# A change to a kernel

A Trainium2 kernel in raw Bass. Each change is traced through the code before it is run; then its result is given, and at the end why.

## The inputs

From the reference program:

~~~python
D_MODEL = 1024
BATCH = 1
SEQ = 1024
DEPTH = 1
PLE_DIM = 256
MIX_WIDTH = D_MODEL
POOL_WIDTH = MIX_WIDTH // 2
POOL_WINDOWS = (2, 4, 8, 16)
N_POOL_GROUPS = len(POOL_WINDOWS)
POOL_GROUP = POOL_WIDTH // N_POOL_GROUPS
HEAD_DIM = 64
ATTN_WIDTH = MIX_WIDTH - POOL_WIDTH
N_Q_HEADS = ATTN_WIDTH // HEAD_DIM
N_KV_HEADS = 2
GQA_GROUP = N_Q_HEADS // N_KV_HEADS
KV_WIDTH = N_KV_HEADS * HEAD_DIM
IN_WIDTH = POOL_WIDTH + ATTN_WIDTH + 2 * KV_WIDTH
WINDOW = 128
BLOCK = 128
D_FF = 4 * D_MODEL
LN_EPS = 1e-5
DEEPNORM_ALPHA = (2 * DEPTH) ** 0.25
DEEPNORM_BETA = (8 * DEPTH) ** -0.25
NEG_INF = -1e30
CHUNK = 64
N_PREV_CHUNKS = 8
BAND = (N_PREV_CHUNKS + 1) * CHUNK
H_A = 8
H_B = 8
W_A = H_A * HEAD_DIM
W_B = H_B * HEAD_DIM
W_MIX = W_A + W_B
W_IN = 3 * W_MIX
REL_CLIP = 128
SB_BLOCK = 128
D_FF_2 = 2816
CONV_WIDTH = 3
N_MOD = 6
EPS = 1e-6
_drawn_inputs = setup_inputs
def setup_inputs(seed=0):
    out = dict(first_inputs(seed))
    for name, value in second_inputs(seed + 1).items():
        if name != "x":
            out[name + "_2"] = value
    return out
def setup_inputs(seed=0):
    import zlib
    import numpy as np
    out = dict(_drawn_inputs(seed))
    spreads = {}
    factors = {'attn_sinks': 8.0, 'ln1_b': 2.676, 'b_ple_gate': 8.0, 'conv_b_2': 5.569}
    for name, (base, spread) in spreads.items():
        noise = np.random.default_rng([zlib.crc32(name.encode()), seed]).standard_normal(out[name].shape)
        drawn = base * np.exp(spread * noise) if base else spread * noise
        out[name] = __import__('jax').numpy.asarray(drawn.astype(out[name].dtype))
    for name, factor in factors.items():
        out[name] = (out[name] * factor).astype(out[name].dtype)
    return out
~~~

## The kernel

This version passes the check below. Parts that the changes do not touch are left out, as marked.

~~~python
import concourse.bass as bass
from concourse import mybir
from contextlib import ExitStack
F32 = mybir.dt.float32
F32R = mybir.dt.float32r
I32 = mybir.dt.int32
ALU = mybir.AluOpType
ACT = mybir.ActivationFunctionType
ds = bass.ds
P = 128
D = 1024
S = 1024
KT = D // P
RT = S // P
HB = 512
# ... lines 16 to 18 left out
QSCALE = 0.125
DFF = 4096
DFF2 = 2816
W1 = 2
WA = 5
# ... lines 24 to 36 left out
    table, unit, tile, chunk, loads = {}, 0, 0, 0, [0, 0]
    for name, n, units in SEGMENTS:
        rows, at = [], list(loads)
# ... lines 40 to 45 left out
        per = [at[0] - loads[0], at[1] - loads[1]]
# ... lines 47 to 53 left out
SEG = stream_table()
class Chain:
    def __init__(self, eng, sem):
        self.eng, self.sem, self.base, self.n, self.at = eng, sem, 0, 0, None
    def enter(self, i, per):
        self.base += self.n
        self.at, self.per, self.n = i, per, 0
    def leave(self, times):
        assert self.n == self.per, (self.n, self.per)
        self.base, self.at, self.n = self.base + times * self.per, None, 0
    def link(self, ins):
        ins.then_inc(self.sem, 1)
        self.n += 1
        if self.at is None:
            self.eng.wait_ge(self.sem, self.base + self.n)
        else:
# ... lines 70 to 77 stand in the diff
    out = out[0]
    ctx = ExitStack()
    with ctx:
        ctx.enter_context(nc.allow_non_contiguous_dma("per-feature vectors go to partitions"))
        def sem(name):
            return ctx.enter_context(nc.semaphore(name))
# ... lines 84 to 88 left out
        def place(name, shape, dt, at):
            return nc.alloc_sbuf_tensor_at(name, shape, dt, offset=at)
        KB = 1024
        R_T = region(64 * KB)
        R_A = region(32 * KB)
        R_H = region(32 * KB)
        R_M = region(32 * KB)
        R_S = region(20 * KB)
        R_W = region(10 * KB)
        R_B = region(26 * KB)
# ... lines 99 to 103 left out
        actT_hi = place("actT_hi", [P, KT, S], F32R, R_T)
        actT_lo = place("actT_lo", [P, KT, S], F32R, R_T + 32 * KB)
        acc = place("acc", [P, RT, D], F32, R_A)
        ypool = place("ypool", [P, 4, S], F32, R_A)
        o1 = place("o1", [P, RT, HB], F32, R_A + 16 * KB)
        hid_hi = place("hid_hi", [P, 4, S], F32R, R_H)
        hid_lo = place("hid_lo", [P, 4, S], F32R, R_H + 16 * KB)
        rows2 = place("rows2", [P, RT, D], F32, R_H)
# ... lines 112 to 124 stand in the diff
        evac = place("evac", [P, 2, S], F32, R_B)
        row_a = place("row_a", [P, D], F32, R_B + 8 * KB)
# ... lines 127 to 140 left out
        prob1 = place("prob1", [P, 2, 2 * P], F32, R_B + 8 * KB)
        pT1_hi = place("pT1_hi", [P, 2, 2 * P], F32R, R_B + 10 * KB)
        pT1_lo = place("pT1_lo", [P, 2, 2 * P], F32R, R_B + 12 * KB)
        NA = WA * P
        prob2 = place("prob2", [P, 2, NA], F32, R_B)
        pT2_hi = place("pT2_hi", [P, 2, NA], F32R, R_B + 5 * KB)
        pT2_lo = place("pT2_lo", [P, 2, NA], F32R, R_B + 10 * KB)
        bias2 = place("bias2", [P, 2, NA], F32, R_B + 15 * KB)
        bias_up = place("bias_up", [P, 2, NA], F32, R_B + 20 * KB)
        logit = place("logit", [P, 3, HB], F32, R_B)
# ... lines 151 to 159 left out
        ident = small("ident", [P, P])
# ... lines 161 to 192 left out
        wcnt_i = small("wcnt_i", [P, 16], I32)
# ... lines 194 to 199 stand in the diff
        w_ready = sem("w_ready")
        tile_done = sem("tile_done")
        m_rows = sem("m_rows")
        t_free = sem("t_free")
        x_used = sem("x_used")
        m_free = sem("m_free")
# ... lines 206 to 211 stand in the diff
        setup = sem("setup")
# ... lines 213 to 220 left out
        v_done = sem("v_done")
        s_done = sem("s_done")
        nm_ready = sem("nm_ready")
        p_ready = sem("p_ready")
        pt_done = sem("pt_done")
        pt_hi_s = sem("pt_hi_s")
        pt_lo_s = sem("pt_lo_s")
        pv_done = sem("pv_done")
# ... lines 229 to 238 left out
        o_done = sem("o_done")
# ... lines 240 to 262 left out
        bias_rdy = sem("bias_rdy")
        b_s = sem("b_s")
        b_l = sem("b_l")
# ... lines 266 to 273 left out
        b_pv = sem("b_pv")
# ... lines 275 to 279 left out
        TILE = {n: SEG[n]["tile"] for n in SEG}
        CH = {n: SEG[n]["chunk"] for n in SEG}
        UN = {n: SEG[n]["unit"] for n in SEG}
# ... lines 283 to 287 left out
        BSTEPS = [(hh, hf, kt) for hh in range(2) for hf in range(2) for kt in range(4 * hf + 3, -1, -1)]
        NB = len(BSTEPS)
# ... lines 290 to 295 stand in the diff
            w_in_t = w_in.rearrange("(k p) n -> p k n", p=P)
# ... lines 297 to 299 left out
            in2_t = w_in2.rearrange("(k p) n -> p k n", p=P)
            up_t = w_up.rearrange("(k p) n -> p k n", p=P)
            def raw_k(slot, a, b):
                return raw[:, slot, a * P:b * P].rearrange("p (k n) -> p k n", n=P)
# ... lines 304 to 329 left out
            with sp.Fori(0, SEG["ff"]["n"]) as i:
                for c, (u, slot, _, _) in enumerate(SEG["ff"]["rows"]):
# ... lines 332 to 334 left out
                    else:
                        sp.dma_start(raw[:, slot, 0:D], w_ff2[ds((i * 4 + (c - 4)) * P, P), :]).then_inc(raw_in[slot], 16)
            with sp.Fori(0, SEG["gate"]["n"]) as i:
                for c, (u, slot, _, _) in enumerate(SEG["gate"]["rows"]):
# ... lines 339 to 350 stand in the diff
            def up_units(name, i, i0):
                nh = sum(r_[0] == "S" for r_ in SEG[name]["rows"]) // 2
                for c, (u, slot, _, _) in enumerate(SEG[name]["rows"]):
                    room(name, None if isinstance(i, int) else i, c)
                    if u == "S":
                        col = i * (4 * P) + ((c // 2) * P + (c % 2) * DFF2 + i0 * 4 * P)
# ... lines 357 to 364 left out
        def _(pool):
# ... lines 366 to 404 left out
            def split(name, i, c):
                seg = SEG[name]
                u, slot, load, t = seg["rows"][c]
                g, size = UN[name] + c, (10 * P if name == "gate" else 8 * P)
                at = 0 if i is None else i
                def val(per, base):
                    return base if i is None else at * per + base
                pool.wait_ge(raw_in[slot], val(seg["per"][slot], load))
                if u == "M":
# ... lines 414 to 428 stand in the diff
                src = raw[:, slot, 0:size]
                nk = size // P
                pool.tensor_tensor(hi.rearrange("p (k n) -> p k n", n=P), src.rearrange("p (k n) -> p k n", n=P),
                                   ones[:, :].unsqueeze(1).to_broadcast([P, nk, P]), ALU.mult).then_inc(split_hi, 1)
# ... lines 433 to 438 stand in the diff
                else:
                    with pool.Fori(0, SEG[name]["n"]) as i:
# ... lines 441 to 443 left out
        def _(pe):
            pe.wait_ge(consts, 1)
            def passes(out_ap, a_hi, a_lo, b_hi, b_lo, start, stop, check=False):
                pe.matmul(out_ap, a_hi, b_hi, start=start, stop=False, skip_group_check=check)
                pe.matmul(out_ap, a_hi, b_lo, start=False, stop=False, skip_group_check=check)
                return pe.matmul(out_ap, a_lo, b_hi, start=False, stop=stop, skip_group_check=check)
# ... lines 450 to 466 left out
            def tile(i, per_u, u, per_t, t, rows=None):
                pe.wait_ge(w_ready, i * per_u + (u + 1))
                if not isinstance(i, int) or t + per_t * i >= 2:
                    pe.wait_ge(t_free, i * per_t + (t - 1))
                if rows is not None:
                    pe.wait_ge(m_free, i * 8 + rows)
                tile_mm(t % 2).then_inc(tile_done, 1)
# ... lines 474 to 489 left out
            def pool_mix(g):
# ... lines 491 to 494 left out
                for half in range(2):
                    last = passes(pt[:, half, :], pwr_hi[:, g, :], pwr_lo[:, g, :],
# ... lines 497 to 531 stand in the diff
                        last = passes(pt[:, hh, qt * 64:(qt + 1) * 64], pT_hi[:, s % 2, j * P:(j + 1) * P],
                                      pT_lo[:, s % 2, j * P:(j + 1) * P], v_hi[:, kt, 64 * hh:64 * hh + 64],
# ... lines 534 to 542 stand in the diff
                outputs(15)
            pe.wait_ge(tp_lo, TPJ["x"] + 16)
            for t in range(6):
                tile(0, 0, t, 0, t)
                if t == 5:
# ... lines 548 to 561 stand in the diff
                    pe.wait_ge(w_ready, u + 4 * c + 4)
                    for r in range(RT):
# ... lines 564 to 628 left out
                gate_back(i, 1)
# ... lines 630 to 640 stand in the diff
                    if hh:
                        pe.wait_ge(bias_cp, i * 4 + (2 * pp + hh))
                    for c0 in range(0, NA, HB):
                        c1 = min(c0 + HB, NA)
# ... lines 645 to 660 stand in the diff
                    hh, hf, kt = BSTEPS[s]
# ... lines 662 to 669 stand in the diff
                    _, n, co = bcols(hf, kt)
# ... lines 671 to 674 left out
                    last = pe.matmul(o, tri[:, which, :], sp_lo[:, s % 2, 0:n], start=False, stop=True,
                                     skip_group_check=True)
                    if sm is not None:
                        last.then_inc(sm, 1)
# ... lines 679 to 684 stand in the diff
                        last = passes(pt[:, hh, qt * 64:(qt + 1) * 64], wt_hi[:, s % 2, j * P:(j + 1) * P],
                                      wt_lo[:, s % 2, j * P:(j + 1) * P], v_hi[:, kt, 64 * hh:64 * hh + 64],
                                      v_lo[:, kt, 64 * hh:64 * hh + 64], s % 12 == 0 and j == 0, False, True)
                    last.then_inc(b_pv, 1)
                scores(0)
# ... lines 690 to 695 stand in the diff
                            sums_of(s - 2, 1, None)
                    if 1 <= s <= NB:
                        at(b_sp, s)
# ... lines 699 to 712 stand in the diff
            pe.wait_ge(gb_rows, 2)
# ... lines 714 to 732 left out
        def _(act):
# ... lines 734 to 769 left out
            def tile_out(i, per, t, buf, func=ACT.Copy, **kw):
                act.wait_ge(tile_done, i * per + (t + 1))
                if not isinstance(i, int) or t + per * i >= 2:
                    act.wait_ge(x_used, i * per + (t - 1))
                act.activation(buf[:, t % 2, :], pd[:, t % 2, :], func, **kw).then_inc(t_free, 1)
# ... lines 775 to 777 left out
            for t in range(5):
                tile_out(0, 0, t, evac_att)
                if t:
                    act.wait_ge(pool_mm, t)
# ... lines 782 to 788 stand in the diff
                    act.activation(prob[:, s % 2, 0:n], prob[:, s % 2, 0:n], ACT.Exp, bias=nmx[:, s:s + 1],
                                   accum_out=den[:, s:s + 1]).then_inc(p_ready, 1)
                def parts(s):
                    n = (min(s % 8, W - 1) + 1) * P
# ... lines 793 to 813 stand in the diff
            for g in range(4):
                act.activation(actT_hi[:, g, :], ypool[:, g, :], ACT.Copy).then_inc(yp_hi, 1)
# ... lines 816 to 854 left out
            def row_squares(n0):
# ... lines 856 to 858 left out
                act.wait_ge(sq_done, n0 + RT)
                act.activation(rms[:, 0:8], ssq[:, 0:8], ACT.Sqrt, bias=eps[:, 1:2], scale=1.0 / D)\
                    .then_inc(ss_done, 1)
# ... lines 862 to 890 stand in the diff
                    if s < NB:
                        n = cols(s)
# ... lines 893 to 899 stand in the diff
                        act.activation(logit[:, (s - 2) % 3, 0:n], logit[:, (s - 2) % 3, 0:n], ACT.Exp)\
                            .then_inc(b_w, 1)
                    if s < NB:
                        n = cols(s)
                        at(b_t, s + 1)
                        act.activation(soft[:, s % 2, 0:n], soft[:, s % 2, 0:n], ACT.Exp).then_inc(b_exp, 1)
# ... lines 906 to 917 stand in the diff
# ... lines 918 to 959 left out
        def _(dve):
            ch = Chain(dve, vchain)
            link = ch.link
            def split(hi, lo, src, sem_):
                link(dve.tensor_copy(hi, src))
                dve.tensor_tensor(lo, src, hi.bitcast(F32), ALU.subtract).then_inc(sem_, 1)
# ... lines 966 to 990 left out
            for g in range(4):
# ... lines 992 to 1005 left out
                dve.sem_inc(x_used, 1)
                if g:
# ... lines 1008 to 1027 stand in the diff
                    if sinks is None:
                        dve.tensor_scalar(nmx[:, s:s + 1], mx[:, s:s + 1], -1.0, None, ALU.mult)\
                            .then_inc(nm_ready, 1)
                    else:
                        h = sinks + 4 * (s // 8)
                        dve.tensor_scalar(nmx[:, s:s + 1], mx[:, s:s + 1], sink[:, h:h + 1], -1.0,
                                          ALU.max, ALU.mult).then_inc(nm_ready, 1)
# ... lines 1035 to 1047 stand in the diff
                    link(dve.tensor_tensor(den[:, :], den[:, :], sden[:, :], ALU.add))
                link(dve.reciprocal(rinv[:, :], den[:, :]))
                for hh in range(2):
                    last = dve.tensor_tensor(o_out(hh), pt[:, hh, :].rearrange("p (r c) -> p r c", c=64),
# ... lines 1052 to 1062 stand in the diff
                    .then_inc(yp_lo, 1)
# ... lines 1064 to 1162 left out
            def scaled_rows(n, rd):
                dve.wait_ge(ss_done, n)
                link(dve.reciprocal(rinv[:, 0:8], rms[:, 0:8]))
                for r in range(RT):
                    last = dve.tensor_scalar(rows2[:, r, :], acc[:, r, :], rinv[:, r:r + 1], None, ALU.mult)
# ... lines 1168 to 1196 stand in the diff
                    return n, co, kt >= 4 * hf, 2 + (hh * 2 + hf) % 2
                for s in range(NB + 2):
                    if s >= 2:
                        n, co, onto, bank = geo(s - 2)
                        lg = logit[:, (s - 2) % 3, 0:n]
                        at(b_c, s - 1)
                        ins = dve.tensor_tensor(lg, lg, pt[:, bank, co:co + n], ALU.subtract)
                        if onto:
                            link(ins)
                            ins = dve.tensor_tensor(lg[:, 0:P], lg[:, 0:P], drop[:, :], ALU.add)
# ... lines 1207 to 1221 left out
                    if s >= 2:
                        z = s - 2
# ... lines 1224 to 1240 stand in the diff
                col = 16 + n if n < 8 else 40 + n - 8
# ... lines 1242 to 1251 left out
            def gated_row(r, row_gate, gt, mf, sem_wait):
                sem_wait()
                dve.wait_ge(m_free, mf)
# ... lines 1255 to 1260 stand in the diff
                    gated_row(r, row_a, gated1, 8 * ch_ + r, lambda: dve.wait_ge(m_rows, 8 * ch_ + r + 1))
# ... lines 1262 to 1266 left out
            def up_tiles(name, i, nh):
                for j in range(nh):
                    dve.wait_ge(x_used, i * 8 + (TILE[name] + 2 * j))
                    for v in range(2):
# ... lines 1271 to 1278 left out
                        ins = dve.scalar_tensor_tensor(out=y[:, 2:S], in0=u[:, 0:S - 2], scalar=cw[:, 0, ds(f, 1)],
# ... lines 1280 to 1330 left out
~~~

## The check

Each version is built for the chip and then run in the instruction-level simulator with its race detector on. The run must end, and the outputs must be finite and agree with the reference within bounds. A version can fail by a data race, a semaphore race, a deadlock, NaN or inf, wrong values, a read of memory that it has not written, or a refusal by the build. The simulator fills memory that was never written with NaN and refuses most reads of bytes that still belong to an earlier tile.

## Change 1, to the kernel above

~~~diff
--- before.py
+++ after.py
@@ -70,8 +70,7 @@
             self.eng.wait_ge(self.sem, self.at * self.per + (self.base + self.n))
 def build(nc, x, p, w_in, w_pool, pool_scale, attn_sinks, w_out, ln1_g, ln1_b, w_ff1, w_ff2,
           ln2_g, ln2_b, w_ple, w_ple_gate, b_ple_gate, c_2, w_ada_2, b_ada_2, w_in_2, rel_rev,
-          g_a_2, g_b_2, w_out_2, w_up_2, conv_w_2, conv_b_2, w_down_2, final_g_2, out,
-          stop=99):
+          g_a_2, g_b_2, w_out_2, w_up_2, conv_w_2, conv_b_2, w_down_2, final_g_2, out):
     x, p, w_in, w_pool, w_out = x[0], p[0, 0], w_in[0], w_pool[0], w_out[0]
     w_ff1, w_ff2, w_ple, w_ple_gate = w_ff1[0], w_ff2[0], w_ple[0], w_ple_gate[0]
     w_ada, w_in2, w_out2, w_up, w_down = w_ada_2[0], w_in_2[0], w_out_2[0], w_up_2[0], w_down_2[0]
@@ -112,13 +111,16 @@
         p_rows = place("p_rows", [P, RT, 256], F32, R_H + 8 * KB)
         mv_hi = place("mv_hi", [P, 4, D], F32R, R_M)
         mv_lo = place("mv_lo", [P, 4, D], F32R, R_M + 16 * KB)
-        q_hi = place("q_hi", [P, S], F32R, R_M)
-        q_lo = place("q_lo", [P, S], F32R, R_M + 4 * KB)
-        k_hi = place("k_hi", [P, S], F32R, R_M + 8 * KB)
-        k_lo = place("k_lo", [P, S], F32R, R_M + 12 * KB)
-        v_hi = place("v_hi", [P, RT, P], F32R, R_M + 16 * KB)
-        v_lo = place("v_lo", [P, RT, P], F32R, R_M + 20 * KB)
+        def qkv_set(name, q_at, kv_at):
+            return dict(
+                q=(place(f"q_hi{name}", [P, S], F32R, q_at), place(f"q_lo{name}", [P, S], F32R, q_at + 4 * KB)),
+                k=(place(f"k_hi{name}", [P, S], F32R, kv_at), place(f"k_lo{name}", [P, S], F32R, kv_at + 4 * KB)),
+                v=(place(f"v_hi{name}", [P, RT, P], F32R, kv_at + 8 * KB),
+                   place(f"v_lo{name}", [P, RT, P], F32R, kv_at + 12 * KB)))
+        att1 = [qkv_set("1a", R_M, R_H + 8 * KB), qkv_set("1b", R_H + 24 * KB, R_H + 8 * KB)]
+        att2 = [qkv_set("2a", R_M, R_M + 8 * KB), qkv_set("2b", R_A, R_A + 8 * KB)]
         evac_att = place("evac_att", [P, 2, S], F32, R_M + 24 * KB)
+        v_cols = place("v_cols", [P, S], F32, R_A + 24 * KB)
         st_hi = place("st_hi", [P, 2, 10, P], F32R, R_S)
         st_lo = place("st_lo", [P, 2, 10, P], F32R, R_S + 10 * KB)
         raw = place("raw", [P, 2, 10 * P], F32, R_W)
@@ -194,6 +196,8 @@
         assert top[0] <= nc.sbuf_usable_end, top[0]
         pd = ctx.enter_context(nc.psum_tensor("pd", [P, 2, 2 * HB], F32))
         pt = ctx.enter_context(nc.psum_tensor("pt", [P, 4, HB], F32))
+        x_mid = nc.dram_tensor("x_mid", [S, D], F32).ap()
+        ptT = pt[:, 2:4, :].rearrange("p a b -> p (a b)")
         ext = nc.dram_tensor("rel_ext", [8, 768], F32)
         raw_in = [sem("raw_in0"), sem("raw_in1")]
         split_hi = sem("split_hi")
@@ -206,6 +210,11 @@
         tp_done = sem("tp_done")
         tp_hi = sem("tp_hi")
         tp_lo = sem("tp_lo")
+        jb_done = sem("jb_done")
+        jb_hi = sem("jb_hi")
+        jb_lo = sem("jb_lo")
+        mid_out = sem("mid_out")
+        mid_in = sem("mid_in")
         x_in = sem("x_in")
         x_back = [sem(f"x_back{r}") for r in range(RT)]
         consts = sem("consts")
@@ -290,6 +299,25 @@
         def bcols(hf, kt):
             q0 = max(kt * P, hf * HB)
             return q0, (hf + 1) * HB - q0, q0 - hf * HB
+        JOBS1 = [("Q", 0), ("Q", 1)]
+        JOBS2 = [("V", 0), ("V", 1), ("Q", 0), ("Q", 1), ("K", 0), ("K", 1), ("T", 0), ("T", 1)]
+        NJ1, NJ2, NL2 = len(JOBS1), len(JOBS2), 6
+        def job_plan(jobs, before, steps, total):
+            work = [(e, kind, half, k) for e, (kind, half) in enumerate(jobs) if kind != "T" for k in range(KT)]
+            parts = [[] for _ in range(total)]
+            rest = work[before:]
+            for g, w in enumerate(rest):
+                parts[g * steps // len(rest)].append(w)
+            for e, (kind, half) in enumerate(jobs):
+                if kind == "T":
+                    parts[total - 2 + half].append((e, kind, half, KT - 1))
+            return work[:before], parts
+        PLAN1 = job_plan(JOBS1, 0, 14, 16)
+        PLAN_A = job_plan(JOBS2, KT, 14, 16)
+        PLAN_B = job_plan(JOBS2, 0, 21, NB)
+        PLAN_ALONE = job_plan(JOBS2, 0, 14, 16)
+        def ended(part):
+            return [(e, kind, half) for e, kind, half, k in part if k == KT - 1]
         block = ctx.enter_context(nc.Block())
         @block.sync
         def _(sp):
@@ -339,12 +367,16 @@
                     room("gate", i, c)
                     sp.dma_start(raw_k(slot, 0, 8), gate_t[:, :, ds((i * 2 + c) * P, P)]).then_inc(raw_in[slot], 16)
                     sp.dma_start(raw_k(slot, 8, 10), ple_t[:, :, ds((i * 2 + c) * P, P)]).then_inc(raw_in[slot], 16)
+            sp.wait_ge(x_used, TILE["in2a"])
+            for r in range(RT):
+                sp.dma_start(x_mid[r * P:(r + 1) * P, :], acc[:, r, :]).then_inc(mid_out, 16)
             for name, base in (("in2a", 0), ("in2b", 1536)):
                 with sp.Fori(0, SEG[name]["n"]) as i:
                     for c, (u, slot, _, _) in enumerate(SEG[name]["rows"]):
+                        col = i * (2 * P) + (base + (c // 3) * P + (c + 2) % 3 * 512)
+                        unit = in2_t[:, :, ds(col, P)]
                         room(name, i, c)
-                        col = i * (2 * P) + (base + (c // 3) * P + (c % 3) * 512)
-                        sp.dma_start(raw_k(slot, 0, 8), in2_t[:, :, ds(col, P)]).then_inc(raw_in[slot], 16)
+                        sp.dma_start(raw_k(slot, 0, 8), unit).then_inc(raw_in[slot], 16)
             for c, (u, slot, _, _) in enumerate(SEG["out2"]["rows"]):
                 room("out2", None, c)
                 sp.dma_start(raw[:, slot, 0:D], w_out2[c * P:(c + 1) * P, :]).then_inc(raw_in[slot], 16)
@@ -414,15 +446,20 @@
                     m = c - sum(r_[0] != "M" for r_ in seg["rows"])
                     j, ch = m % 4, CH[name] + m // 4
                     if name == "out" and m == 0:
-                        pool.wait_ge(pv_done, 64)
+                        pool.wait_ge(s_done, 48)
                     if name == "out2" and m == 0:
-                        pool.wait_ge(b_pv, 4 * NB)
+                        pool.wait_ge(b_pv, 3 * NB)
                     if j == 0 and ch > 0:
                         pool.wait_ge(m_rows, val(8, 8 * ch))
                     hi, lo = mv_hi[:, j, :], mv_lo[:, j, :]
                 else:
                     T = TILE[name] + t
-                    if i is not None or T >= 2:
+                    if name in ("in2a", "in2b"):
+                        w = T - TILE["in2a"] - 2
+                        pool.wait_ge(jb_done, val(2 * NJ2, 4 * NJ1 + NJ2 * (w // 3) + 2 * (w % 3) + 2))
+                    elif name == "in" and T >= 8:
+                        pool.wait_ge(jb_done, NJ1 * (T - 7))
+                    elif i is not None or T >= 2:
                         pool.wait_ge(tile_done, val(seg["tiles"], T - 1))
                     hi = st_hi[:, T % 2, 0:size // P, :].rearrange("p k n -> p (k n)")
                     lo = st_lo[:, T % 2, 0:size // P, :].rearrange("p k n -> p (k n)")
@@ -433,6 +470,8 @@
                 pool.wait_ge(split_hi, val(seg["units"], g + 1))
                 pool.tensor_tensor(lo, src, hi.bitcast(F32), ALU.subtract).then_inc(w_ready, 1)
             for name in order:
+                if name == "in2a":
+                    pool.wait_ge(tile_done, TILE["in2a"])
                 if SEG[name]["n"] == 1:
                     for c in range(SEG[name]["units"]):
                         split(name, None, c)
@@ -497,35 +536,77 @@
                                   d_hi[:, half * HB:(half + 1) * HB], d_lo[:, half * HB:(half + 1) * HB],
                                   True, True)
                 last.then_inc(pool_mm, 1)
-            def v_rows(t, n, i=0, per=0):
-                pe.wait_ge(t_free, i * 6 + (t + 1))
+            def v_rows(t):
+                pe.wait_ge(t_free, t + 1)
                 for r in range(RT):
                     last = pe.transpose(pt[:, 2 + r // 4, (r % 4) * P:(r % 4 + 1) * P],
                                         evac_att[:, t % 2, r * P:(r + 1) * P], ident[:, :])
                 last.then_inc(v_done, 1)
-            def soft_pair(W, prob, pT_hi, pT_lo, st, i=0, per=0):
+            def product(bank, slot, half, k):
+                return passes(pd[:, 0, bank * HB:(bank + 1) * HB], st_hi[:, slot, k, :], st_lo[:, slot, k, :],
+                              actT_hi[:, k, half * HB:(half + 1) * HB], actT_lo[:, k, half * HB:(half + 1) * HB],
+                              k == 0, k == KT - 1)
+            def jobs1(j, part):
+                for e, _, half, k in part:
+                    if k == 0:
+                        if half == 0:
+                            pe.wait_ge(w_ready, 7 + j)
+                        if j:
+                            pe.wait_ge(jb_lo, NJ1 * j + e - 1)
+                    last = product(half, j % 2, half, k)
+                    if k == KT - 1:
+                        last.then_inc(jb_done, 1)
+            def jobs2(i, q, part):
+                for e, kind, half, k in part:
+                    if k == 0 or kind == "T":
+                        if kind != "T" and half == 0:
+                            pe.wait_ge(w_ready, i * 6 + (UN["in2a"] + 3 * q + e // 2 + 1))
+                        if e in (2, 3):
+                            pe.wait_ge(jb_hi, i * (2 * NJ2) + (4 * NJ1 + NJ2 * q + e - 1))
+                        elif e < 2:
+                            pe.wait_ge(jb_lo, i * (2 * NL2) + (4 * NJ1 + NL2 * q + e - 1))
+                        else:
+                            pe.wait_ge(jb_lo, i * (2 * NL2) + (4 * NJ1 + NL2 * q + e - 3))
+                    if kind == "T":
+                        for r in range(4):
+                            last = pe.transpose(pd[:, 0, half * HB + r * P:half * HB + (r + 1) * P],
+                                                v_cols[:, (4 * half + r) * P:(4 * half + r + 1) * P], ident[:, :])
+                    else:
+                        last = product(half, (3 * q + e // 2) % 2, half, k)
+                    if k == KT - 1:
+                        last.then_inc(jb_done, 1)
+            def soft_pair(W, prob, pT_hi, pT_lo, kv, st, i, per, pair, qk_ready, v_ready, before, beside):
+                (q_hi, q_lo), (k_hi, k_lo), (v_hi, v_lo) = kv["q"], kv["k"], kv["v"]
                 def scores(s):
                     hh, qt = s // 8, s % 8
                     n = min(qt, W - 1) + 1
                     k0 = (qt - n + 1) * P
-                    if s >= 2:
-                        pe.wait_ge(pt_lo_s, i * per + (st + s - 1))
+                    if s >= 1:
+                        pe.wait_ge(nm_ready, i * per + (st + s))
+                    else:
+                        qk_ready()
                     b = slice(64 * hh, 64 * hh + 64)
                     for c0 in range(0, n * P, HB):
                         c1 = min(c0 + HB, n * P)
-                        last = passes(pd[:, s % 2, c0:c1], q_hi[b, qt * P:(qt + 1) * P],
+                        last = passes(pd[:, 1, c0:c1], q_hi[b, qt * P:(qt + 1) * P],
                                       q_lo[b, qt * P:(qt + 1) * P], k_hi[b, k0 + c0:k0 + c1],
                                       k_lo[b, k0 + c0:k0 + c1], True, True)
                     last.then_inc(s_done, 1)
                 def turn(s):
                     pe.wait_ge(p_ready, i * per + (st + s + 1))
+                    if s >= 1:
+                        pe.wait_ge(pt_lo_s, i * per + (st + s))
                     for j in range(min(s % 8, W - 1) + 1):
-                        last = pe.transpose(pd[:, s % 2, j * P:(j + 1) * P],
+                        last = pe.transpose(ptT[:, j * P:(j + 1) * P],
                                             prob[:, s % 2, j * P:(j + 1) * P], ident[:, :])
                     last.then_inc(pt_done, 1)
                 def outputs(s):
                     hh, qt = s // 8, s % 8
                     n = min(qt, W - 1) + 1
+                    if s == 0:
+                        v_ready()
+                        if st or pair:
+                            pe.wait_ge(o_done, i * 2 + pair)
                     pe.wait_ge(pt_lo_s, i * per + (st + s + 1))
                     for j in range(n):
                         kt = qt - n + 1 + j
@@ -534,9 +615,11 @@
                                       v_lo[:, kt, 64 * hh:64 * hh + 64], j == 0, j == n - 1)
                     last.then_inc(pv_done, 1)
                 scores(0)
+                before()
                 for s in range(16):
                     if s + 1 < 16:
                         scores(s + 1)
+                    beside(s)
                     turn(s)
                     if s:
                         outputs(s - 1)
@@ -548,14 +631,19 @@
                     pool_mix(3)
                 elif 1 <= t <= 3:
                     pool_mix(t - 1)
-            v_rows(5, 0)
+            v_rows(5)
+            pe.wait_ge(t_free, 6)
+            for part in PLAN1[1]:
+                jobs1(0, part)
+            def nothing(s=0):
+                pass
             for j in range(4):
-                if j:
-                    pe.wait_ge(x_used, 6 + j)
-                tile(0, 0, 6 + j, 0, 6 + j)
-                pe.wait_ge(x_used, 7 + j)
-                soft_pair(W1, prob1, pT1_hi, pT1_lo, 16 * j)
+                soft_pair(W1, prob1, pT1_hi, pT1_lo, att1[j % 2], 16 * j, 0, 0, j,
+                          lambda: pe.wait_ge(jb_lo, NJ1 * j + 2),
+                          lambda: pe.wait_ge(x_used, 6),
+                          nothing, lambda s: jobs1(j + 1, PLAN1[1][s]) if j < 3 else None)
             pe.wait_ge(o_done, 4)
+            pe.sem_inc(tile_done, 4)
             transposes("o1", o1, range(4))
             def out_chunks(ch, u, hi, lo, name, tiles):
                 for c in range(2):
@@ -630,11 +718,6 @@
             pe.wait_ge(row_rd, 1)
             transposes("m1", rows2, range(8))
             pe.wait_ge(tp_lo, TPJ["m1"] + 16)
-            def proj(name, i, pp):
-                for c in range(3):
-                    tile(i, 6, UN[name] + 3 * pp + c, 6, TILE[name] + 3 * pp + c)
-                v_rows(TILE[name] + 3 * pp + 2, 0, i)
-                pe.wait_ge(x_used, i * 6 + (TILE[name] + 3 * pp + 3))
             def bias_flip(i, pp):
                 pe.wait_ge(bias_in, i * 32 + (16 * pp + 16))
                 for hh in range(2):
@@ -645,16 +728,23 @@
                         last = pe.matmul(pt[:, 2 + c0 // HB, 0:c1 - c0], flip[:, :], bias_up[:, hh, c0:c1],
                                          start=True, stop=True)
                     last.then_inc(bias_mm, 1)
+            pe.wait_ge(t_free, TILE["in2a"])
+            for part in PLAN_ALONE[1]:
+                jobs2(0, 0, part)
+            def a_ready(i, pp, n):
+                pe.wait_ge(jb_lo, i * (2 * NL2) + (4 * NJ1 + NL2 * pp + n))
             with pe.Fori(0, 2) as i:
                 for pp in range(2):
-                    proj("in2a", i, pp)
-                    bias_flip(i, pp)
-                    pe.wait_ge(bias_rdy, i * 4 + (2 * pp + 2))
-                    soft_pair(WA, prob2, pT2_hi, pT2_lo, 64 + 16 * pp, i, 32)
-            def stick_pair(i, pp):
-                st, per = NB * pp, 2 * NB
+                    def before():
+                        jobs2(i, pp + 1, PLAN_A[0])
+                        bias_flip(i, pp)
+                    soft_pair(WA, prob2, pT2_hi, pT2_lo, att2[pp], 64 + 16 * pp, i, 32, 4 + pp,
+                              lambda: a_ready(i, pp, 4), lambda: a_ready(i, pp, 6),
+                              before, lambda s: jobs2(i, pp + 1, PLAN_A[1][s]))
+            def stick_pair(pair, kv):
+                (q_hi, q_lo), (k_hi, k_lo), (v_hi, v_lo) = kv["q"], kv["k"], kv["v"]
                 def at(sem_, n):
-                    pe.wait_ge(sem_, i * per + (st + n))
+                    pe.wait_ge(sem_, NB * pair + n)
                 def seg(s):
                     return BSTEPS[s][0] * 2 + BSTEPS[s][1]
                 def scores(s):
@@ -662,8 +752,10 @@
                     q0, n, _ = bcols(hf, kt)
                     if s >= 2:
                         at(b_l, s - 1)
+                    elif s == 0:
+                        pe.wait_ge(jb_lo, 4 * NJ1 + NL2 * (4 + pair) + 4)
                     b = slice(64 * hh, 64 * hh + 64)
-                    passes(pd[:, s % 2, 0:n], k_hi[b, kt * P:(kt + 1) * P], k_lo[b, kt * P:(kt + 1) * P],
+                    passes(pd[:, 1, (s % 2) * HB:(s % 2) * HB + n], k_hi[b, kt * P:(kt + 1) * P], k_lo[b, kt * P:(kt + 1) * P],
                            q_hi[b, q0:q0 + n], q_lo[b, q0:q0 + n], True, True).then_inc(b_s, 1)
                 def sums_of(s, which, sm):
                     hh, hf, kt = BSTEPS[s]
@@ -679,6 +771,9 @@
                 def outputs(s):
                     hh, hf, kt = BSTEPS[s]
                     q0, n, _ = bcols(hf, kt)
+                    if s == 0:
+                        pe.wait_ge(jb_lo, 4 * NJ1 + NL2 * (5 + pair))
+                        pe.wait_ge(o_done, 8 + pair)
                     at(b_ws, s + 1)
                     for j in range(n // P):
                         qt = q0 // P + j
@@ -690,6 +785,8 @@
                 for s in range(NB + 2):
                     if s + 1 < NB:
                         scores(s + 1)
+                    if s < NB and pair < 3:
+                        jobs2(0, 5 + pair, PLAN_B[1][s])
                     if 2 <= s:
                         at(b_sub, s - 1)
                         if s - 1 < NB and seg(s - 1) == seg(s - 2):
@@ -699,14 +796,13 @@
                         sums_of(s - 1, 0, b_c)
                     if 2 <= s:
                         outputs(s - 2)
-            with pe.Fori(0, 2) as i:
-                for pp in range(2):
-                    proj("in2b", i, pp)
-                    stick_pair(i, pp)
+            for pair in range(4):
+                stick_pair(pair, att2[pair % 2])
             for n in range(16):
                 pe.wait_ge(diag_rdy, n + 1)
                 if n == 0:
                     pe.wait_ge(o_done, 12)
+                    pe.sem_inc(tile_done, 24)
                 pe.matmul(pt[:, n // 4, (n % 4) * P:(n % 4 + 1) * P], ones[:, :], diag[:, :],
                           start=True, stop=True).then_inc(bc_mm, 1)
             pe.wait_ge(row_rd, 2)
@@ -782,7 +878,21 @@
                     act.activation(ypool[:, t - 1, :], pt[:, 0:2, :].rearrange("p a b -> p (a b)"), ACT.Copy,
                                    scale=pscale[:, t - 1:t]).then_inc(pool_out, 1)
             tile_out(0, 0, 5, evac_att)
-            def soft_pair(prob, pT_hi, W, st, sinks, i=0, per=0):
+            def job_hi(i, n, kv, ends):
+                for e, kind, half in ends:
+                    act.wait_ge(jb_done, i * (2 * NJ2) + (n + e + 1))
+                    src = pd[:, 0, half * HB:(half + 1) * HB]
+                    cols = slice(half * HB, (half + 1) * HB)
+                    if kind == "V":
+                        act.activation(v_cols[:, cols], src, ACT.Copy).then_inc(jb_hi, 1)
+                    elif kind == "T":
+                        act.activation(kv["v"][0][:, 4 * half:4 * half + 4, :].rearrange("p a b -> p (a b)"),
+                                       src, ACT.Copy).then_inc(jb_hi, 1)
+                    elif kind == "Q":
+                        act.activation(kv["q"][0][:, cols], src, ACT.Copy, scale=QSCALE).then_inc(jb_hi, 1)
+                    else:
+                        act.activation(kv["k"][0][:, cols], src, ACT.Copy).then_inc(jb_hi, 1)
+            def soft_pair(prob, pT_hi, W, st, sinks, i, per, jobs):
                 def exps(s):
                     n = (min(s % 8, W - 1) + 1) * P
                     act.wait_ge(nm_ready, i * per + (st + s + 1))
@@ -793,21 +903,28 @@
                     act.wait_ge(pt_done, i * per + (st + s + 1))
                     if s >= 2:
                         act.wait_ge(pv_done, i * per + (st + s - 1))
-                    act.activation(pT_hi[:, s % 2, 0:n], pd[:, s % 2, 0:n], ACT.Copy).then_inc(pt_hi_s, 1)
+                    act.activation(pT_hi[:, s % 2, 0:n], ptT[:, 0:n], ACT.Copy).then_inc(pt_hi_s, 1)
                 for s in range(16):
                     exps(s)
                     if s:
                         parts(s - 1)
+                        jobs(s - 1)
                 parts(15)
+                jobs(15)
                 if sinks is not None:
                     for hh in range(2):
                         h = sinks + 4 * hh
                         act.activation(sden[:, 8 * hh:8 * hh + 8], nmx[:, 8 * hh:8 * hh + 8], ACT.Exp,
                                        bias=sink[:, h:h + 1]).then_inc(sink_e, 1)
+            for part in PLAN1[1]:
+                job_hi(0, 0, att1[0], ended(part))
             for j in range(4):
-                tile_out(0, 0, 6 + j, evac_att, scale=QSCALE)
-                soft_pair(prob1, pT1_hi, W1, 16 * j, j)
+                if j:
+                    act.wait_ge(o_done, j)
+                soft_pair(prob1, pT1_hi, W1, 16 * j, j, 0, 0,
+                          lambda s: job_hi(0, NJ1 * (j + 1), att1[(j + 1) % 2], ended(PLAN1[1][s])) if j < 3 else None)
             act.wait_ge(o_done, 4)
+            act.sem_inc(t_free, 4)
             act.dma_start(row_a[:, :], spread(ln1_g, 0, D)).then_inc(gb_in, 16)
             act.dma_start(row_b[:, :], spread(ln1_b, 0, D)).then_inc(gb_in, 16)
             act.wait_ge(tile_done, 10)
@@ -862,29 +979,29 @@
             act.wait_ge(x_used, TILE["in2a"])
             row_squares(0)
             tp_scaled("m1", lambda k: modT[:, 8 + k:9 + k], lambda k: modT[:, k:k + 1])
-            def proj_out(name, i, pp):
-                t = TILE[name] + 3 * pp
-                tile_out(i, 6, t, evac_att, scale=QSCALE)
-                tile_out(i, 6, t + 1, evac_att)
-                tile_out(i, 6, t + 2, evac_att)
             rel_ap = rel_rev
             act.dma_start(ext.ap()[:, 511:767], rel_ap[:, 0:256]).then_inc(ext_in, 16)
             act.dma_start(ext.ap()[:, 0:511].unsqueeze(2), bass.AP(rel_rev.tensor, 0, [[257, 8], [0, 511], [1, 1]])).then_inc(ext_in, 16)
             act.wait_ge(ext_in, 32)
+            act.wait_ge(mid_out, 16 * RT)
+            for part in PLAN_ALONE[1]:
+                job_hi(0, 4 * NJ1, att2[0], ended(part))
             with act.Fori(0, 2) as i:
                 for pp in range(2):
+                    def jobs(part):
+                        job_hi(i, 4 * NJ1 + NJ2 * (pp + 1), att2[(pp + 1) % 2], ended(part))
+                    act.wait_ge(o_done, i * 2 + (4 + pp))
                     act.dma_start(bias_up[:, :, :], bass.AP(ext, i * (4 * 768) + 2 * pp * 768,
                                                             [[1, P], [768, 2], [1, NA]])).then_inc(bias_in, 16)
-                    proj_out("in2a", i, pp)
+                    jobs(PLAN_A[0])
                     for hh in range(2):
                         act.wait_ge(bias_mm, i * 4 + (2 * pp + hh + 1))
                         act.activation(bias2[:, hh, :], pt[:, 2:4, :].rearrange("p a b -> p (a b)")[:, 0:NA],
                                        ACT.Copy).then_inc(bias_cp, 1)
-                    soft_pair(prob2, pT2_hi, WA, 64 + 16 * pp, None, i, 32)
-            def stick_pair(i, pp):
-                st, per = NB * pp, 2 * NB
+                    soft_pair(prob2, pT2_hi, WA, 64 + 16 * pp, None, i, 32, lambda s: jobs(PLAN_A[1][s]))
+            def stick_pair(pair):
                 def at(sem_, n):
-                    act.wait_ge(sem_, i * per + (st + n))
+                    act.wait_ge(sem_, NB * pair + n)
                 def cols(s):
                     return bcols(*BSTEPS[s][1:])[1]
                 for s in range(NB + 2):
@@ -893,7 +1010,8 @@
                         at(b_s, s + 1)
                         if s >= 3:
                             at(b_ws, s - 2)
-                        act.activation(logit[:, s % 3, 0:n], pd[:, s % 2, 0:n], ACT.Copy).then_inc(b_l, 1)
+                        act.activation(logit[:, s % 3, 0:n], pd[:, 1, (s % 2) * HB:(s % 2) * HB + n], ACT.Copy)\
+                            .then_inc(b_l, 1)
                     if s >= 2:
                         at(b_sub, s - 1)
                         n = cols(s - 2)
@@ -906,12 +1024,15 @@
                         at(b_exp, s + 1)
                         act.activation(soft[:, s % 2, 0:n], soft[:, s % 2, 0:n], ACT.Ln, bias=1.0)\
                             .then_inc(b_ln, 1)
+                    if 1 <= s <= NB and pair < 3:
+                        job_hi(0, 4 * NJ1 + NJ2 * (5 + pair), att2[(pair + 1) % 2], ended(PLAN_B[1][s - 1]))
             act.preload_act_table_set("natural_log_exp_and_others")
-            with act.Fori(0, 2) as i:
-                for pp in range(2):
-                    proj_out("in2b", i, pp)
-                    stick_pair(i, pp)
+            for pair in range(4):
+                act.wait_ge(o_done, 8 + pair)
+                stick_pair(pair)
             act.wait_ge(o_done, 12)
+            act.sem_inc(t_free, 24)
+            act.dma_start(acc[:, :, :], x_mid.rearrange("(r p) n -> p r n", p=P)).then_inc(mid_in, 16)
             for n in range(16):
                 r, h = n // 2, n % 2
                 if n >= 2:
@@ -1008,20 +1129,35 @@
                     dve.wait_ge(pool_mm, g)
                 split(d_hi[:, :], d_lo[:, :], src, d_ready)
             dve.wait_ge(t_free, 5)
-            split(k_hi[:, :], k_lo[:, :], evac_att[:, 0, :], x_used)
-            def v_split(i, n, per):
-                dve.wait_ge(v_done, i * per + n)
-                split(v_hi[:, :, :].rearrange("p a b -> p (a b)"), v_lo[:, :, :].rearrange("p a b -> p (a b)"),
-                      pt[:, 2:4, :].rearrange("p a b -> p (a b)"), x_used)
-            v_split(0, 1, 0)
-            def soft_pair(prob, pT_hi, pT_lo, W, bias_ap, st, sinks, o_out, i=0, per=0):
+            split(att1[0]["k"][0][:, :], att1[0]["k"][1][:, :], evac_att[:, 0, :], x_used)
+            dve.wait_ge(v_done, 1)
+            split(att1[0]["v"][0][:, :, :].rearrange("p a b -> p (a b)"),
+                  att1[0]["v"][1][:, :, :].rearrange("p a b -> p (a b)"), ptT[:, :], x_used)
+            def job_lo(i, n, kv, ends):
+                for e, kind, half in ends:
+                    if kind == "V":
+                        continue
+                    dve.wait_ge(jb_hi, i * (2 * NJ2) + (n + e + 1))
+                    src = pd[:, 0, half * HB:(half + 1) * HB]
+                    cols = slice(half * HB, (half + 1) * HB)
+                    if kind == "Q":
+                        hi, lo = kv["q"]
+                        dve.scalar_tensor_tensor(out=lo[:, cols], in0=src, scalar=QSCALE, in1=hi[:, cols].bitcast(F32),
+                                                 op0=ALU.mult, op1=ALU.subtract).then_inc(jb_lo, 1)
+                    elif kind == "K":
+                        hi, lo = kv["k"]
+                        dve.tensor_tensor(lo[:, cols], src, hi[:, cols].bitcast(F32), ALU.subtract).then_inc(jb_lo, 1)
+                    else:
+                        hi, lo = (t_[:, 4 * half:4 * half + 4, :].rearrange("p a b -> p (a b)") for t_ in kv["v"])
+                        dve.tensor_tensor(lo, src, hi.bitcast(F32), ALU.subtract).then_inc(jb_lo, 1)
+            def soft_pair(prob, pT_hi, pT_lo, W, bias_ap, st, sinks, o_out, i, per, jobs):
                 def top(s):
                     n = (min(s % 8, W - 1) + 1) * P
                     dve.wait_ge(s_done, i * per + (st + s + 1))
                     if s >= 2:
                         dve.wait_ge(pt_done, i * per + (st + s - 1))
                     dve.memset(nmx[:, s:s + 1], 0.0)
-                    link(dve.tensor_tensor_reduce(out=prob[:, s % 2, 0:n], in0=pd[:, s % 2, :][:, 0:n],
+                    link(dve.tensor_tensor_reduce(out=prob[:, s % 2, 0:n], in0=pd[:, 1, 0:n],
                                                   in1=bias_ap(s // 8)[:, W * P - n:W * P], scale=1.0,
                                                   scalar=-3e38, op0=ALU.add, op1=ALU.max,
                                                   accum_out=mx[:, s:s + 1]))
@@ -1035,13 +1171,15 @@
                 def low(s):
                     n = (min(s % 8, W - 1) + 1) * P
                     dve.wait_ge(pt_hi_s, i * per + (st + s + 1))
-                    dve.tensor_tensor(pT_lo[:, s % 2, 0:n], pd[:, s % 2, 0:n], pT_hi[:, s % 2, 0:n].bitcast(F32),
+                    dve.tensor_tensor(pT_lo[:, s % 2, 0:n], ptT[:, 0:n], pT_hi[:, s % 2, 0:n].bitcast(F32),
                                       ALU.subtract).then_inc(pt_lo_s, 1)
                 for s in range(16):
                     top(s)
                     if s:
                         low(s - 1)
+                        jobs(s - 1)
                 low(15)
+                jobs(15)
                 dve.wait_ge(pv_done, i * per + (st + 16))
                 if sinks is not None:
                     dve.wait_ge(sink_e, 2 * (sinks + 1))
@@ -1052,11 +1190,14 @@
                                              rinv[:, 8 * hh:8 * hh + 8].unsqueeze(2).to_broadcast([P, 8, 64]),
                                              ALU.mult)
                 last.then_inc(o_done, 1)
+            for part in PLAN1[1]:
+                job_lo(0, 0, att1[0], ended(part))
             for j in range(4):
-                dve.wait_ge(t_free, 7 + j)
-                split(q_hi[:, :], q_lo[:, :], evac_att[:, j % 2, :], x_used)
                 soft_pair(prob1, pT1_hi, pT1_lo, W1, lambda hh: bias1[:, j + 4 * hh, :], 16 * j, j,
-                          lambda hh: o1[:, :, (j + 4 * hh) * 64:(j + 4 * hh + 1) * 64])
+                          lambda hh: o1[:, :, (j + 4 * hh) * 64:(j + 4 * hh + 1) * 64], 0, 0,
+                          lambda s: job_lo(0, NJ1 * (j + 1), att1[(j + 1) % 2], ended(PLAN1[1][s]))
+                          if j < 3 else None)
+            dve.sem_inc(x_used, 4)
             for g in range(4):
                 dve.wait_ge(yp_hi, g + 1)
                 dve.tensor_tensor(actT_lo[:, g, :], ypool[:, g, :], actT_hi[:, g, :].bitcast(F32), ALU.subtract)\
@@ -1168,29 +1309,25 @@
                 last.then_inc(row_rd, 1)
             scaled_rows(1, 1)
             tp_lo_scaled("m1")
-            def proj_split(name, i, pp, nv):
-                t = TILE[name] + 3 * pp
-                for n, (hi, lo) in enumerate(((q_hi, q_lo), (k_hi, k_lo))):
-                    dve.wait_ge(t_free, i * 6 + (t + n + 1))
-                    split(hi[:, :], lo[:, :], evac_att[:, (t + n) % 2, :], x_used)
-                v_split(i, nv + pp, 2)
             def rows_of(i, col):
                 return rows2[:, :, ds(i * 256 + col, 64)]
+            for part in PLAN_ALONE[1]:
+                job_lo(0, 4 * NJ1, att2[0], ended(part))
             with dve.Fori(0, 2) as i:
-                ch.enter(i, 2 * (3 + 16 + 1))
+                ch.enter(i, 2 * (16 + 1))
                 for pp in range(2):
-                    proj_split("in2a", i, pp, 2)
                     dve.wait_ge(bias_cp, i * 4 + (2 * pp + 2))
                     dve.memset(bias2[0:64, :, 576:640], -BIG).then_inc(bias_rdy, 1)
                     dve.memset(bias2[64:128, :, 0:64], -BIG).then_inc(bias_rdy, 1)
                     dve.wait_ge(bias_rdy, i * 4 + (2 * pp + 2))
                     soft_pair(prob2, pT2_hi, pT2_lo, WA, lambda hh: bias2[:, hh, :], 64 + 16 * pp, None,
-                              lambda hh: rows_of(i, (2 * pp + hh) * 64), i, 32)
+                              lambda hh: rows_of(i, (2 * pp + hh) * 64), i, 32,
+                              lambda s: job_lo(i, 4 * NJ1 + NJ2 * (pp + 1), att2[(pp + 1) % 2],
+                                               ended(PLAN_A[1][s])))
             ch.leave(2)
-            def stick_pair(i, pp):
-                st, per = NB * pp, 2 * NB
+            def stick_pair(pair):
                 def at(sem_, n):
-                    dve.wait_ge(sem_, i * per + (st + n))
+                    dve.wait_ge(sem_, NB * pair + n)
                 def geo(s):
                     hh, hf, kt = BSTEPS[s]
                     _, n, co = bcols(hf, kt)
@@ -1224,17 +1361,16 @@
                         n = geo(z)[0]
                         at(b_w, z + 1)
                         split(wt_hi[:, z % 2, 0:n], wt_lo[:, z % 2, 0:n], logit[:, z % 3, 0:n], b_ws)
+                    if 1 <= s <= NB and pair < 3:
+                        job_lo(0, 4 * NJ1 + NJ2 * (5 + pair), att2[(pair + 1) % 2], ended(PLAN_B[1][s - 1]))
                 at(b_pv, NB)
                 for hh in range(2):
-                    last = dve.tensor_copy(rows_of(i, HB + (2 * pp + hh) * 64),
+                    last = dve.tensor_copy(rows_of(0, HB + (2 * pair + hh) * 64),
                                            pt[:, hh, :].rearrange("p (r c) -> p r c", c=64))
                 last.then_inc(o_done, 1)
-            with dve.Fori(0, 2) as i:
-                ch.enter(i, 2 * (3 + 24 * 3 + 16 * 2))
-                for pp in range(2):
-                    proj_split("in2b", i, pp, 6)
-                    stick_pair(i, pp)
-            ch.leave(2)
+            for pair in range(4):
+                stick_pair(pair)
+            dve.sem_inc(x_used, 24)
             for n in range(16):
                 if n:
                     dve.wait_ge(bc_mm, n)
@@ -1255,6 +1391,7 @@
                 link(dve.tensor_tensor(gt[:, :], pdr(r), row_gate[:, :], ALU.mult))
                 dve.tensor_tensor(acc[:, r, :], acc[:, r, :], gt[:, :], ALU.add).then_inc(m_free, 1)
             dve.wait_ge(gb_rows, 2)
+            dve.wait_ge(mid_in, 16)
             for c in range(2):
                 for r in range(RT):
                     ch_ = CH["out2"] + c
~~~

### Trace

1. Hunks in order.
- `build`: drops `stop=99`.
- Buffers: `qkv_set` makes `att1` (q in R_M or R_H+24K, k/v both at R_H+8K) and `att2` (R_M, R_A); `v_cols` at R_A+24K.
- `x_mid` in DRAM; `ptT` views `pt[:,2:4]`; semaphores `jb_done/jb_hi/jb_lo/mid_out/mid_in`.
- Job plans `PLAN1`, `PLAN_A`, `PLAN_B`, `PLAN_ALONE`.
- SP: saves `acc` to `x_mid`; unit order becomes v, q, k.
- Pool: new slot waits, and `s_done` 48 and `b_pv` 3*NB for `mv`.
- PE: projections go to `pd[:,0]`, scores to `pd[:,1]`, transposes to `ptT`, with jobs between steps; `sem_inc` 4 and 24.
- ACT and DVE: `job_hi`, `job_lo`, matching `sem_inc`s, reload of `acc`, `stick_pair` unrolled, chain lengths.

2. Regions. `att1[0]` q is R_M 0..8K; k/v is R_H 8..24K; `att1[1]` q is R_H 24..32K. `att2[0]` fills R_M 0..24K, `att2[1]` R_A 0..24K, `v_cols` R_A 24..28K. All fit their 32K regions. In attention 1 `ypool` and `o1` hold R_A and nothing of `att2` is used yet.

3. Who writes `att1[1]["k"]` and `["v"]`? Only `att1[0]`'s names are written, by the DVE split after tile 4 and by the split after `v_done`. Both names are placed at `R_H + 8 * KB` with equal shapes and offsets, so pairs 1 and 3 read written bytes. The tensors are raw fixed-address placements, not pool tiles. Whether the builder tracks writers by name is not visible in the printed lines.

4. Is R_H free during attention 1? `rows2` and `hid` live there; both are first written after attention 1. When `p_rows` (R_H 8..16K) is loaded lies in left-out lines, and stays unsettled.

5. Job counts. `JOBS2` order is V0 V1 Q0 Q1 K0 K1 T0 T1, so `jb_done` and `jb_hi` rise by 8 per pair and `jb_lo` by 6, since V is skipped by `continue`. Attention 1 contributes 4*2 = 8 to each. Bank reuse:
- Q0 (e=2) waits `jb_hi` 8+8q+1, V0's copy.
- K0 (e=4) waits `jb_lo` 8+6q+1, Q0's low part.
- T0 (e=6) waits 8+6q+3, K0's.
- V0 of the next pair (e=0) waits 8+6q-1, which is T0 of pair q-1, its fifth low part.

Halves 0 and 1 are separate banks (HB fp32 is 2 KiB), so a read of one beside PE's write of the other does not collide; the Trainium skill's PSUM page raises the error only within one bank and quadrant.

6. Weight slots. In `jobs2` the slot is `(3q + e//2) % 2`; Pool uses `T % 2`. With 10 + 32 + 8 tiles before it, judging by the printed loops, `TILE["in2a"]` is even and these agree. Pool's release:
- T offset 3, w=1: `jb_done` 8+0+2+2=12, pair 0's Q1, which used slot 1.
- i=1, offset 0, w=-2: `w//3`=-1, `w%3`=1, giving 16+8-8+4=20, pair 1's Q1 (unit 4).
- in2b offset 12, w=10: 8+24+4=36, pair 3's Q1.

For `in`, T=8 waits 2 and T=9 waits 4, the jobs of tiles 6 and 7. The SP columns `(c + 2) % 3 * 512` give 1024, 0, 512: V, Q, K as consumed.

7. Could attention deadlock? In `soft_pair` PE runs scores(s+1), `beside(s)`, turn(s). A job ending in part p is split after `parts(p)` and `low(p)`, which need nothing that PE issues later than turn(p). `PLAN_A` spreads 40 products over 14 parts, so K0 starts at least two parts after Q0 ends. K1 ends in part 13, T1 sits in part 15: its low part needs turn(13), already issued. `PLAN_B`: 48 over 21, K1 ends in part 20, T1 in part 23; ACT and DVE handle part 20 at s=21, whose `b_t`, `b_w` and `b_sub` needs come from PE issues up to iteration 21. No cycle appears. ACT's wait `o_done, i*2+(4+pp)` is met by the pair before, whose DVE tail does not need the new `bias_up`.

8. Score and transpose banks. `pd[:,1]` is overwritten by scores(s) after `nm_ready` st+s, and the reduce that reads it is linked before `nmx`. turn(s) waits `pt_lo_s` st+s for s>=1. For s=0 there is no such wait: is `ptT` still being read? At j=0 the readers are DVE's v split; turn(0) needs `p_ready`, hence `nm_ready`, issued later on DVE's in-order queue behind linked operations. For j>=1 outputs(15) already waited the last low part. For `att2` the reader is ACT's bias copy, and DVE's `bias_cp` wait precedes `nm_ready`. Ordered in each case.

9. `pt[:,0:2]`: outputs(0) waits `o_done` pair, so DVE's normalising read is over. In `stick_pair` it waits `8+pair`, and 4+4 pairs precede it. `den` is safe too, as ACT waits `o_done, j`.

10. Early `mv` loads. `out` starts after `s_done` 48: pairs 0..2 are scored, the last reader of R_M's q is pair 2, and pair 3 uses R_H. `out2` starts after `b_pv` 72: pair 2, the last user of `att2[0]`, is finished, and pair 3 lies in R_A. Jobs for pair 3 target `att2[1]`. No overlap remains.

11. `acc` spill. SP waits `x_used, TILE["in2a"]`, the wait ACT uses before `row_squares`; eight DMAs reach 128, and ACT waits `16 * RT` before writing `v_cols`. `att2[1]` is written only after that, since its first job follows on ACT. DVE's reads of `acc` in `scaled_rows` precede `row_rd`, the m1 transposes and the jobs. The reload is issued after `o_done` 12, following DVE's `b_pv` wait, so PE is done with R_A; DVE waits `mid_in` 16 before the out2 rows.

12. Padding counts. Tiles 6..9 no longer increment: `tile_done`, `t_free` and `x_used` stand at 6 and get 4; later 12+12 tiles get 24. A `sem_inc` is a sequencer act and may precede earlier completions, but PE and ACT wait `o_done` first. DVE's `x_used` lets ACT write `evac`, yet ACT has waited `o_done` itself.

13. Chain. The `in2a` body links 16 reduces and one reciprocal per pair: 2*(16+1), as asserted. `stick_pair` outside a loop counts from `base` after `leave(2)`.

14. New operands. `scalar_tensor_tensor` has one PSUM input; the V transposes read SBUF fp32 into one bank; Pool touches only SBUF. Removing `bias_rdy` from PE is covered, since DVE waits on it itself.

15. No fault follows from the printed lines. Riskiest is `att2[1]` and `v_cols` over live `acc`, closed by `act.wait_ge(mid_out, 16 * RT)` and `dve.wait_ge(mid_in, 16)`. Residual doubt is the unseen `p_rows` load and the doubly named k/v. The forecast is a pass.

Verdict before the run: it passes the check (chance of passing: 73 in 100).

### Result

The version read memory that it had not written, or went out of bounds.

~~~text
RuntimeError: Attempt to read data for sbuf tensor k_hi1b_68 (id: 25) accessed memory that's potentially conflicting with
  - k_hi1a_62 (line 89, 
~~~

## Trying a fix

The message, cut after "(line 89, ", reports a read of `k_hi1b_68` whose memory potentially conflicts with `k_hi1a_62`. The `att1` line sets it off: `qkv_set` runs twice with the same `kv_at`, `R_H + 8 * KB`, and so places two tensors over the same bytes for each of k and v. The splits after tile 4 and `v_done` write only `att1[0]`. `JOBS1` holds only Q jobs, so nothing writes `att1[1]["k"]` or `att1[1]["v"]`. Pair 1 takes `att1[j % 2]`, and its scores read `k_hi1b`, bytes that still belong to `k_hi1a`. The v names would fail next. Step 3 saw the double names but judged by address alone. Both sets need the same k and v handles; copying would add work for identical data. Both `att2` sets are written in full by their own jobs.

~~~diff
--- before.py
+++ after.py
@@ -118,5 +118,7 @@
                 v=(place(f"v_hi{name}", [P, RT, P], F32R, kv_at + 8 * KB),
                    place(f"v_lo{name}", [P, RT, P], F32R, kv_at + 12 * KB)))
-        att1 = [qkv_set("1a", R_M, R_H + 8 * KB), qkv_set("1b", R_H + 24 * KB, R_H + 8 * KB)]
+        att1 = [qkv_set("1a", R_M, R_H + 8 * KB)]
+        att1.append(dict(att1[0], q=(place("q_hi1b", [P, S], F32R, R_H + 24 * KB),
+                                     place("q_lo1b", [P, S], F32R, R_H + 28 * KB))))
         att2 = [qkv_set("2a", R_M, R_M + 8 * KB), qkv_set("2b", R_A, R_A + 8 * KB)]
         evac_att = place("evac_att", [P, 2, S], F32, R_M + 24 * KB)
~~~

Pairs 1 and 3 now read k and v through the tensors that were written, while their q keeps its own 8 KiB at the end of R_H. No address, instruction or semaphore count changes, and no aliased name is left in either set. The remaining risk is a second fault that the early stop hid: the unseen `p_rows` load over R_H, or a count in the second attention. The traced counts agree, so a pass is likely. Chance of passing: 80 in 100.

The patched version passed the check.

The run confirms that the double names were the fault and that no second one that this check finds stood behind it; the patched version was not run on a chip. "The v names would fail next" is false: `passes` reads `k_lo` in the second matmul of `scores`, so `k_lo1b` comes before them. The patch only quiets the check: the bytes read are the same as before. It gives up no overlap and no part of the change.

## Why change 1 failed

The deciding rule is that most reads through one tensor of bytes last written through another are refused, the score matmul's read among them. It comes from the check's statement and the message. Before the change one `k_hi`, `k_lo`, `v_hi` and `v_lo` served every pair, so the name written was always the name read.

The address, shape and dtype are equal, and pair 1's scores follow pair 0's use of the same data, so a chip would read the right bytes; the checker alone objects.

The trace in hindsight. Step 3 went wrong. It found the right place, that only `att1[0]`'s names are written, and then concluded "so pairs 1 and 3 read written bytes" from equal offsets. It added that tracking by name "is not visible in the printed lines". The printed check says the simulator "refuses most reads of bytes that still belong to an earlier tile", and the step took raw fixed-address placement to be exempt without grounds.

Step 15 ranked the doubly named k/v as residual doubt, though it is met at the first score matmul of pair 1. This run stopped early and left most of the other steps untested; the patched version keeps the lines they rest on, and it passed.

To carry over. When a change places a second named tensor over bytes already held by another, check that the bytes read under a name were last written under that same name; equal address, shape and dtype do not satisfy this checker.
